# A change to a kernel

A Trainium2 kernel in raw Bass. Each change is traced through the code before it is run; then its result is given, and at the end why.

## The inputs

From the reference program:

~~~python
D_MODEL = 1024
BATCH = 1
SEQ = 256
DEPTH = 2
FOX_HEADS = 8
FOX_HEAD_DIM = 64
FOX_WIDTH = FOX_HEADS * FOX_HEAD_DIM
MLA_HEADS = 8
MLA_NOPE_DIM = 64
MLA_ROPE_DIM = 32
MLA_V_DIM = 64
MLA_WIDTH = MLA_HEADS * MLA_V_DIM
D_MIX = FOX_WIDTH + MLA_WIDTH
Q_LORA_RANK = 256
KV_LORA_RANK = 128
ROPE_THETA = 10000.0
IN_WIDTH = 3 * FOX_WIDTH + FOX_HEADS + Q_LORA_RANK + KV_LORA_RANK + MLA_ROPE_DIM
Q_BLOCK = 128
N_GROUPS = 8
EXPERTS_PER_GROUP = 4
N_EXPERTS = N_GROUPS * EXPERTS_PER_GROUP
TOP_K_IN_GROUP = 2
D_EXPERT = 256
EXPERT_BLOCK = 128
NORM_EPS = 1e-6
MIX_WIDTH = D_MODEL // 2
RET_HEAD_DIM = 128
RET_HEADS = MIX_WIDTH // RET_HEAD_DIM
RET_CHUNK = 128
ROPE_BASE = 10000.0
RWKV_HEAD_DIM = 64
RWKV_HEADS = MIX_WIDTH // RWKV_HEAD_DIM
DECAY_LORA = 64
AAA_LORA = 64
GATE_LORA = 128
CONV_WIDTH = 3
N_BRANCHES = 3
RET_COLS = 4 * MIX_WIDTH
RWKV_COLS = 3 * MIX_WIDTH + DECAY_LORA + AAA_LORA + GATE_LORA
CONV_COLS = 3 * MIX_WIDTH
N_GROUPS_2 = 4
TOP_K = 2
def setup_inputs(seed=0):
    out = dict(first_inputs(seed))
    for name, value in second_inputs(seed + 1).items():
        if name != "x":
            out[name + "_2"] = value
    return out
def setup_inputs(seed=0):
    import zlib
    import numpy as np
    out = dict(_drawn_inputs(seed))
    spreads = {}
    factors = {'q_norm': 2.889,
     'norm1_g_2': 3.206,
     'norm2_g_2': 3.994,
     'final_norm_g_2': 8.601,
     'b_ada_2': 2.672,
     'b_gate_2': 8.0,
     'ret_gn_g_2': 8.0,
     'rwkv_k_k_2': 17.804,
     'rwkv_gn_g_2': 29.979,
     'b_router_group_2': 22.755,
     'b_router_expert_2': 7.081}
    for name, (base, spread) in spreads.items():
        noise = np.random.default_rng([zlib.crc32(name.encode()), seed]).standard_normal(out[name].shape)
        drawn = base * np.exp(spread * noise) if base else spread * noise
        out[name] = __import__('jax').numpy.asarray(drawn.astype(out[name].dtype))
    for name, factor in factors.items():
        out[name] = (out[name] * factor).astype(out[name].dtype)
    return out
~~~

## The kernel

This version passes the check below. Parts that the changes do not touch are left out, as marked.

~~~python
from contextlib import ExitStack
import numpy as np
import concourse.bass as bass
from concourse import mybir
F32 = mybir.dt.float32
I32 = mybir.dt.int32
ALU = mybir.AluOpType
ACT = mybir.ActivationFunctionType
AX = mybir.AxisListType.X
P = 128
L = 2
T = 256
TT = T // P
# ... lines 14 to 21 left out
NE = 32
# ... lines 23 to 85 left out
R1_N, R2_N = NG1 + NE, NG2 + NE
# ... lines 87 to 92 left out
def build(nc, dram, out):
    ctx = ExitStack()
    with ctx:
# ... lines 96 to 119 left out
        arena = sb("arena", [P, 22016])
# ... lines 121 to 698 left out
        def head_rms_out(l, ada, extra_in):
# ... lines 700 to 705 left out
            nr1 = NG1 + NE
# ... lines 707 to 1624 left out
        QUAD = 4
        NQ = NE // QUAD
        ROUNDS = T // WIN
        ITEMS = NQ + 2 * T // WIN
        xtok = ar(0, TT, D)
        Xw = xnT[:, 0:4, :].rearrange("p a (b s) -> p (a b) s", s=P)
        Yw = xnT[:, 4:8, :].rearrange("p a t -> p (a t)")
# ... lines 1632 to 1634 left out
        gwT = ar(4096, T)
        rank_tab = ar(4352, ROUNDS * NE * TT)
        gate_tab = ar(4864, (NQ + 1) * QUAD * TT)
        extra = [ar(5632 + SLOT * i, SLOT) for i in range(4)]
        RANK_AT, GATE_AT, LOADS_AT, QUAD_AT, LAST_AT = (i * (ITEMS + 1) for i in range(5))
        def moe(tag, feed, n0, f, extra_in, early, ng, gain, shift, gate_col, after):
            epg = NE // ng
            nr = ng + NE
            ft = f // P
            shared = f < MW
            per_turn = 3 * QUAD * f // MW
            n_gu = QUAD if shared else 2 * QUAD
# ... lines 1647 to 1650 left out
            onehot_ready, low_gathered, high_gathered, low_taken, high_taken, silu_ready, hid_made, hid_turned, hidT_ready, gw_ready, gw_turned, gwT_ready, y1_done, y1_taken, y0_taken, sum_ready = (
                sem(f"{tag}_{n}") for n in ("onehot", "xlow", "xhigh", "xlowtaken", "xhightaken", "silu", "hid", "hidturned", "hidT", "gw", "gwturned", "gwT", "y1", "y1taken", "y0taken", "sum"))
# ... lines 1653 to 1667 left out
            z, zs, ez, sel = (ar(at + 200 + 64 * i, TT, NE) for i in range(4))
            v8 = ar(at + 520, TT, 8)
            d21 = ar(at + 540, TT, 1)
            count = ar(at + 560, NE)
            most, rounds, cum = (ar(at + 600 + 8 * i, NQ) for i in range(3))
            more = ar(at + 640, NQ, ROUNDS - 1)
            past = ar(at + 720, ITEMS + 1, NQ)
# ... lines 1675 to 1681 left out
            def items(eng):
                return eng.value_load(meta[0:1, 0:1], min_val=NQ, max_val=ITEMS)
# ... lines 1684 to 1687 left out
            with nc.Block() as block:
                @block.sync
                def _(sp):
# ... lines 1691 to 1702 left out
                    if per_turn == RING:
                        for q in range(1, NQ):
# ... lines 1705 to 1708 left out
                        past_end = sp.value_load(offs[0:1, LAST_AT + NQ - 1:LAST_AT + NQ], min_val=0, max_val=ITEMS * per_turn) + per_turn
                    else:
                        n_items = items(sp)
                        q = sp.value_load(offs[0:1, QUAD_AT + 1:QUAD_AT + 2], min_val=0, max_val=NQ - 1)
                        for n in range(per_turn):
                            sp.wait_ge(w_used(), per_turn + (n0 + n - RING + 1) - (held if n < RING else 0))
                            fetch(q, n)
                        with sp.Fori(2, n_items) as it:
                            q = sp.value_load(offs[0:1, bass.ds(QUAD_AT + it, 1)], min_val=0, max_val=NQ - 1)
                            for n in range(per_turn):
                                sp.wait_ge(w_used(), it * per_turn + (n0 + n - RING + 1))
                                fetch(q, n)
                        past_end = n_items * per_turn
                    if after:
                        ahead = first_chunks(*after)
                        for n in range(RING):
                            sp.wait_ge(w_used(), past_end + (n0 + n - RING + 1))
                            load_early(sp, n, place(r0 + n), *ahead[n])
                @block.tensor
                def _(pe):
                    def turn_tokens(t):
                        for i in range(2):
                            for k in range(4):
                                last = nc.tensor.transpose(bank[(6, 7, 0, 1)[2 * t + i]][:, P * k:P * k + P], hT[:, 4 * i + k, P * t:P * t + P], K("ident"))
                            last.then_inc(tok_turned, 1)
                    turn_tokens(0)
                    turn_tokens(1)
                    pe.wait_ge(sel_ready, 1)
                    tri = K("tri")
                    o = bank[5]
                    nc.tensor.matmul(o[:, 0:NE], tri[:, 0:P], sel[:, 0, :], start=True, stop=True)
                    nc.tensor.matmul(o[:, NE:2 * NE], K("ones"), sel[:, 0, :], start=True, stop=False)
                    nc.tensor.matmul(o[:, NE:2 * NE], tri[:, T + P:2 * T], sel[:, 1, :], start=False, stop=True)
                    for t in range(TT):
                        last = nc.tensor.matmul(o[:, 2 * NE:3 * NE], K("ones"), sel[:, t, :], start=t == 0, stop=t == TT - 1)
                    last.then_inc(rank_ready, 1)
                    def gather():
                        for d in range(KT):
                            for t in range(TT):
                                last = nc.tensor.matmul(gather_banks[d // 4][:, P * (d % 4):P * (d % 4) + P], xtok[:, t, P * d:P * d + P], onehot[:, t, :],
                                                        start=t == 0, stop=t == TT - 1)
                            if d == 3:
                                last.then_inc(low_gathered, 1)
                        last.then_inc(high_gathered, 1)
                    def combine(ready=None, ds=range(KT)):
                        for d in ds:
                            last = nc.tensor.matmul(bank[d // 2][:, T * (d % 2):T * (d % 2) + T], Yw[:, P * d:P * d + P], gwT, start=False, stop=ready is not None, skip_group_check=True)
                            if ready is not None and d % 2:
                                last.then_inc(ready, 1)
                    pe.wait_ge(tok_taken, 4)
                    for b in range(4):
                        nc.tensor.matmul(bank[b][:, 0:1], K("ones"), K("zeros"), start=True, stop=False, skip_group_check=True)
                    pe.wait_ge(onehot_ready, 1)
                    gather()
                    def item(it, more, first_item=False):
                        if first_item:
                            loads = 0
                        elif per_turn == RING:
                            loads = pe.value_load(offs[0:1, bass.ds(LOADS_AT + it, 1)], min_val=0, max_val=16 * NQ)
                        else:
                            loads = it * (16 * per_turn // RING)
                        def here(n):
                            if first_item and n >= kept:
                                pe.wait_ge(extra_in, 16 * extras)
                                return extra[spots[n - kept]]
                            if first_item and held:
                                pe.wait_ge(w_loaded((n0 + n) % RING), 16 * ((n0 + n) // RING + 1))
                                return ring[:, place(n0 + n), :]
                            pe.wait_ge(w_loaded(slot(n)), loads + 16 * ((r0 + n) // RING + 1))
                            return ring[:, place(r0 + n), :]
                        pe.wait_ge(low_taken, it + 1)
                        pe.wait_ge(y1_taken, it + 1)
                        for o, first in ((gate_bank, 0),) if shared else ((gate_bank, 0), (up_bank, QUAD)):
                            if first:
                                pe.wait_ge(y0_taken, it + 1)
                            for k in range(KT):
                                if k == 4 and first == 0:
                                    pe.wait_ge(high_taken, it + 1)
                                n = first + k // 2
                                if k % 2 == 0:
                                    w = here(n)
                                for e in range(QUAD):
                                    at = MW * (QUAD * (k % 2) + e)
                                    last = nc.tensor.matmul(o[rows(e), :], Xw[:, k, rows(e)], w[:, at:at + MW], start=k == 0, stop=k == KT - 1)
# ... lines 1793 to 1800 stand in the diff
                        pe.wait_ge(hid_made, it + 1)
                        for j in range(ft):
                            last = nc.tensor.transpose(gate_bank[:, P * j:P * j + P], hid[:, P * j:P * j + P], K("ident"))
                        last.then_inc(hid_turned, 1)
                        pe.wait_ge(gw_ready, it + 1)
                        for t in range(TT):
                            last = nc.tensor.transpose(y0_bank[:, P * t:P * t + P], gw[:, t, :], K("ident"))
                        last.then_inc(gw_turned, 1)
                        pe.wait_ge(hidT_ready, it + 1)
                        pe.wait_ge(gwT_ready, it + 2)
                        for j in range(ft):
                            n = n_gu + j
                            w = here(n)
                            for half, o in ((1, y1_bank), (0, y0_bank)):
                                for e in range(QUAD):
                                    at = D * e + MW * half
                                    last = nc.tensor.matmul(o[rows(e), :], hidT[:, j, rows(e)], w[:, at:at + MW], start=j == 0, stop=j == ft - 1)
                                if half == 1 and j == ft - 1:
                                    last.then_inc(y1_done, 1)
                            last.then_inc(w_used(), 1)
                    item(0, True, True)
                    pe.wait_ge(tables_ready, 1)
                    n_items = items(pe)
                    with pe.Fori(1, n_items - 1) as it:
                        item(it, True)
                    item(n_items - 1, False)
                    pe.wait_ge(y1_taken, n_items + 1)
                    combine(sum_ready, range(4, 8))
                    pe.wait_ge(y0_taken, n_items + 1)
                    combine(sum_ready, range(4))
                    norm_sums(pe, norms, bank[4], PAIRS)
                @block.scalar
                def _(act):
                    def take_token(i):
                        act.wait_ge(tok_turned, i + 1)
                        nc.scalar.activation(xtok[:, i // 2, MW * (i % 2):MW * (i % 2) + MW], bank[(6, 7, 0, 1)[i]][:, :], ACT.Copy, scale=root_tok[:, i // 2:i // 2 + 1]).then_inc(tok_taken, 1)
                    def take_low():
                        for d in range(4):
                            at_d = gather_banks[0][:, P * d:P * d + P]
                            if shift is None:
                                last = nc.scalar.activation(Xw[:, d, :], at_d, ACT.Copy, scale=gain[:, d:d + 1])
                            else:
                                last = nc.scalar.activation(Xw[:, d, :], at_d, ACT.Identity, scale=gain[:, d:d + 1], bias=shift[:, d:d + 1])
                        last.then_inc(low_taken, 1)
                    for i in range(4):
                        take_token(i)
                    nc.scalar.preload_act_table(ACT.Exp)
                    act.wait_ge(gs_ready, 1)
                    nc.scalar.activation(ge, gs, ACT.Exp).then_inc(ge_ready, 1)
                    act.wait_ge(zs_ready, 2)
                    nc.scalar.activation(ez, zs, ACT.Exp).then_inc(ze_ready, 1)
                    nc.scalar.activation(d21, d21, ACT.Exp).then_inc(ze_ready, 1)
                    act.wait_ge(tok_taken, 4)
                    nc.scalar.copy(spare[:, 0:1], K("zeros")).then_inc(y1_taken, 1)
                    act.wait_ge(low_gathered, 1)
                    take_low()
                    nc.scalar.preload_act_table(ACT.Silu)
                    def item(it, more):
                        used(act, it, QUAD - 1)
                        nc.scalar.activation(silu[:, 0:f], gate_bank[:, 0:f], ACT.Silu).then_inc(silu_ready, 1)
                        if more:
                            act.wait_ge(low_gathered, it + 2)
                            take_low()
                        act.wait_ge(hid_turned, it + 1)
                        nc.scalar.copy(hidT[:, 0:ft, :], gate_bank[:, 0:f].rearrange("p (j s) -> p j s", j=ft)).then_inc(hidT_ready, 1)
                        act.wait_ge(y1_done, it + 1)
                        nc.scalar.copy(Yw[:, MW:D], y1_bank[:, :]).then_inc(y1_taken, 1)
                    item(0, True)
                    act.wait_ge(tables_ready, 1)
                    n_items = items(act)
                    with act.Fori(1, n_items - 1) as it:
                        item(it, True)
                    item(n_items - 1, False)
# ... lines 1874 to 1882 stand in the diff
                        for n in range(EXTRA1):
                            pool.wait_ge(extra_in, 16 * extras)
                            pool.wait_ge(w_used(), last_item + (n0 + n + 1))
                            nc.gpsimd.tensor_copy(ring[:, place(r0 + n), :], extra[spots[n]]).then_inc(w_loaded(slot(n)), 16)
                @block.vector
                def _(dve):
                    then = step(dve, s_dve)
                    def slots_of(ranks):
                        return nc.vector.tensor_tensor(onehot.rearrange("p t (e s) -> p t e s", e=QUAD), iota.unsqueeze(1).unsqueeze(1).broadcast_to([P, TT, QUAD, WIN]),
                                                       ranks.rearrange("p (t e) -> p t e", t=TT).unsqueeze(3).broadcast_to([P, TT, QUAD, WIN]), ALU.is_equal).then_inc(onehot_ready, 1)
                    def weigh(gates):
                        return nc.vector.tensor_tensor(gw.rearrange("p t (e s) -> p t e s", e=QUAD), onehot.rearrange("p t (e s) -> p t e s", e=QUAD),
                                                       gates.rearrange("p (t e) -> p t e", t=TT).unsqueeze(3).broadcast_to([P, TT, QUAD, WIN]), ALU.mult).then_inc(gw_ready, 1)
                    def take_high():
                        for d in range(4, KT):
                            at_d = gather_banks[1][:, P * (d - 4):P * (d - 4) + P]
                            if shift is None:
                                last = nc.vector.tensor_scalar(Xw[:, d, :], at_d, gain[:, d:d + 1], None, ALU.mult)
                            else:
                                last = nc.vector.tensor_scalar(Xw[:, d, :], at_d, gain[:, d:d + 1], shift[:, d:d + 1], ALU.mult, ALU.add)
                        last.then_inc(high_taken, 1)
                    def by_quad(x):
                        return x.rearrange("p t (q e) -> p t q e", e=QUAD)
                    o = bank[4]
                    if shift is None:
                        then(nc.vector.tensor_tensor(lg, o[:, 0:TT * nr].rearrange("p (t n) -> p t n", t=TT), root_tok.unsqueeze(2).broadcast_to([P, TT, nr]), ALU.mult))
                    else:
                        for t in range(TT):
                            then(nc.vector.scalar_tensor_tensor(lg[:, t, :], o[:, nr * t:nr * t + nr], root_tok[:, t:t + 1], route_base, ALU.mult, ALU.add))
                    g, e = lg[:, :, 0:ng], lg[:, :, ng:nr]
                    then(nc.vector.tensor_reduce(gtop, g, AX, ALU.max))
                    nc.vector.tensor_tensor(gs, g, gtop.broadcast_to([P, TT, ng]), ALU.subtract).then_inc(gs_ready, 1)
                    dve.wait_ge(gs_ready, 1)
                    then(nc.vector.tensor_scalar(pen, gs, 0.0, -BIG, ALU.is_lt, ALU.mult))
                    then(nc.vector.tensor_tensor(z.rearrange("p t (g e) -> p t g e", g=ng), e.rearrange("p t (g e) -> p t g e", g=ng),
                                                 pen.unsqueeze(3).broadcast_to([P, TT, ng, epg]), ALU.add))
                    for t in range(TT):
                        then(nc.vector.max(v8[:, t, :], z[:, t, :]))
                    nc.vector.tensor_tensor(sel, z, v8[:, :, 1:2].broadcast_to([P, TT, NE]), ALU.is_ge).then_inc(sel_ready, 1)
                    nc.vector.tensor_tensor(zs, z, v8[:, :, 0:1].broadcast_to([P, TT, NE]), ALU.subtract).then_inc(zs_ready, 1)
                    nc.vector.tensor_tensor(d21, v8[:, :, 1:2], v8[:, :, 0:1], ALU.subtract).then_inc(zs_ready, 1)
                    dve.wait_ge(sel_ready, 1)
                    dve.wait_ge(rank_ready, 1)
                    then(nc.vector.tensor_tensor(rank_tab[:, 0:NE * TT].rearrange("p (q t e) -> p t q e", t=TT, e=QUAD), by_quad(bank[5][:, 0:2 * NE].rearrange("p (t e) -> p t e", t=TT)),
                                                 by_quad(sel), ALU.mult))
                    slots_of(rank_tab[:, 0:QUAD * TT])
                    nc.vector.tensor_copy(count, bank[5][:, 2 * NE:3 * NE]).then_inc(y0_taken, 1)
                    dve.wait_ge(ge_ready, 1)
                    then(nc.vector.tensor_reduce(gsum, ge, AX, ALU.add))
                    dve.wait_ge(ze_ready, 2)
                    then(nc.vector.scalar_tensor_tensor(coef, d21, 1.0, gsum, ALU.add, ALU.mult))
                    then(nc.vector.reciprocal(coef, coef))
                    then(nc.vector.tensor_tensor(ez, ez, coef.broadcast_to([P, TT, NE]), ALU.mult))
                    then(nc.vector.tensor_tensor(gate_tab[:, 0:NE * TT].rearrange("p (q t e) -> p t q e", t=TT, e=QUAD), by_quad(ez), by_quad(sel), ALU.mult))
                    dve.wait_ge(onehot_ready, 1)
                    weigh(gate_tab[:, 0:QUAD * TT])
                    dve.wait_ge(high_gathered, 1)
                    take_high()
                    dve.wait_ge(y0_taken, 1)
                    then(nc.vector.tensor_reduce(most, count.rearrange("p (q e) -> p q e", e=QUAD), AX, ALU.max))
                    then(nc.vector.tensor_scalar(most, most, 1.0 / WIN, None, ALU.mult))
                    then(nc.vector.tensor_tensor(more, most.unsqueeze(2).broadcast_to([P, NQ, ROUNDS - 1]), iota[:, 0:ROUNDS - 1].unsqueeze(1).broadcast_to([P, NQ, ROUNDS - 1]), ALU.is_gt))
                    then(nc.vector.tensor_reduce(rounds, more, AX, ALU.add))
                    then(nc.vector.tensor_scalar(rounds, rounds, 1.0, None, ALU.add))
                    then(nc.vector.tensor_tensor_scan(cum, K("ones")[:, 0:NQ], rounds, 0.0, ALU.mult, ALU.add))
                    then(nc.vector.tensor_tensor(past, iota[:, 0:ITEMS + 1].unsqueeze(2).broadcast_to([P, ITEMS + 1, NQ]), cum.unsqueeze(1).broadcast_to([P, ITEMS + 1, NQ]), ALU.is_gt))
                    then(nc.vector.tensor_reduce(quad_of, past, AX, ALU.add))
                    then(nc.vector.tensor_tensor(past, past, rounds.unsqueeze(1).broadcast_to([P, ITEMS + 1, NQ]), ALU.mult))
                    then(nc.vector.tensor_reduce(before_it, past, AX, ALU.add))
                    then(nc.vector.scalar_tensor_tensor(before_it, iota[:, 0:ITEMS + 1], -1.0, before_it, ALU.add, ALU.subtract))
                    nc.vector.tensor_scalar(offs[:, GATE_AT:GATE_AT + ITEMS + 1], quad_of, float(QUAD * TT), None, ALU.mult)
                    nc.vector.tensor_scalar(offs[:, LOADS_AT:LOADS_AT + ITEMS + 1], quad_of, 16.0, None, ALU.mult)
                    nc.vector.tensor_copy(offs[:, QUAD_AT:QUAD_AT + ITEMS + 1], quad_of)
                    nc.vector.tensor_scalar(offs[:, LAST_AT:LAST_AT + NQ], cum, -1.0, float(per_turn), ALU.add, ALU.mult)
                    nc.vector.tensor_copy(meta[:, 0:1], cum[:, NQ - 1:NQ])
                    then(nc.vector.tensor_scalar(quad_of, quad_of, float(QUAD * TT), None, ALU.mult))
                    for r in range(1, ROUNDS):
                        nc.vector.tensor_scalar(rank_tab[:, NE * TT * r:NE * TT * (r + 1)], rank_tab[:, 0:NE * TT], float(-WIN * r), None, ALU.add)
                    then(nc.vector.scalar_tensor_tensor(offs[:, RANK_AT:RANK_AT + ITEMS + 1], before_it, float(NE * TT), quad_of, ALU.mult, ALU.add))
                    nc.vector.memset(spare[:, 1:2], 0.0).then_inc(tables_ready, 1)
                    dve.wait_ge(tables_ready, 1)
                    def item(it, more):
                        if more:
                            dve.wait_ge(low_gathered, it + 1)
                            dve.wait_ge(high_gathered, it + 1)
                            dve.wait_ge(gw_ready, it + 1)
                            off = dve.value_load(offs[0:1, bass.ds(RANK_AT + it + 1, 1)], min_val=0, max_val=NE * TT * ROUNDS - QUAD * TT)
                            slots_of(rank_tab[:, bass.ds(off, QUAD * TT)])
                        dve.wait_ge(silu_ready, it + 1)
                        used(dve, it, n_gu - 1)
                        up_at = f if shared else 0
                        nc.vector.tensor_tensor(hid[:, 0:f], up_bank[:, up_at:up_at + f], silu[:, 0:f], ALU.mult).then_inc(hid_made, 1)
                        if more:
# ... lines 1976 to 1981 stand in the diff
                            dve.wait_ge(onehot_ready, it + 2)
                            weigh(gate_tab[:, bass.ds(off, QUAD * TT)])
                        used(dve, it, per_turn - 1)
                        nc.vector.tensor_copy(Yw[:, 0:MW], y0_bank[:, :]).then_inc(y0_taken, 1)
                    n_items = items(dve)
                    with dve.Fori(0, n_items - 1) as it:
                        item(it, True)
                    item(n_items - 1, False)
                    for i in range(KT):
                        d = 2 * PAIRS[i // 2] + i % 2
                        dve.wait_ge(sum_ready, i // 2 + 1)
                        y = bank[d // 2][:, T * (d % 2):T * (d % 2) + T]
                        if gate_col is None:
                            last = nc.vector.tensor_tensor(hT[:, d, :], hT[:, d, :], y, ALU.add)
                        else:
                            last = nc.vector.scalar_tensor_tensor(hT[:, d, :], y, gate_col[:, d:d + 1], hT[:, d, :], ALU.mult, ALU.add)
                        last.then_inc(norms[0], 1)
        def next_layer(last_used):
            now = sets[turn[0]]
            nums = sorted(s.num for s in layer_sems + now["loaded"] + [now["used"], now["vec_in"]])
            firsts = [n for n in nums if n - 1 not in nums]
            lasts = [n for n in nums if n + 1 not in nums]
            with nc.Block() as block:
                @block.sync
                def _(sp):
                    for a, b in zip(firsts, lasts):
                        sp.sem_clear(range(a, b + 1))
            turn[0] = 1 - turn[0]
            base[0] = place(last_used)
        def final_norm1():
            norms = norm_sems("nf")
            with nc.Block() as block:
                @block.scalar
                def _(act):
                    norm_squares(act, norms, bank[0])
                @block.tensor
                def _(pe):
                    norm_sums(pe, norms, bank[0])
                @block.vector
                def _(dve):
                    norm_scale(dve, norms[0], VG("final_norm"), hT)
        def store():
            scaled, stored = sem("nf2_scaled"), sem("out_stored")
            with nc.Block() as block:
                @block.vector
                def _(dve):
                    norm_scale(dve, scaled, VG("final_norm_g_2"), hT)
                @block.sync
                def _(sp):
                    for i in range(4):
                        sp.wait_ge(scaled, 2 * i + 2)
                        sp.dma_start(out[:, 2 * i:2 * i + 2, :], hT[:, 2 * i:2 * i + 2, :]).then_inc(stored, 16)
                    sp.wait_ge(stored, 64)
        setup()
        for l in range(L):
            with ExitStack() as stack:
                owners.append(stack)
                layer_sems.clear()
                ada = ada_sems()
                project1(l, ada)
                attention()
                extra_in = sem("extra_in")
                head_rms_out(l, ada, extra_in)
                moe("e1", lambda q, n: dram["w_exp1"][l, 6 * q + n], MOE1, F1, extra_in, (2,), NG1, gains[:, 1, :], None, None, (1, 1) if l + 1 < L else (2, 0))
                next_layer(MOE1)
                owners.pop()
        final_norm1()
        for l in range(L):
            with ExitStack() as stack:
                owners.append(stack)
                layer_sems.clear()
                project2(l)
                rwkv_solve()
                merge(l)
                extra_in = sem("extra_in")
                project_out2(l, extra_in)
                moe("e2", lambda q, n: dram["w_exp2"][l, q * 12 + n], MOE2, F2, extra_in, (0, 1, 3), NG2, gains[:, 1, :], mod[:, 24:32], mod[:, 40:48], (2, l + 1) if l + 1 < L else None)
                next_layer(MOE2 - EXTRA2)
                owners.pop()
        store()
# ... lines 2062 to 2120 left out
~~~

## The check

Each version is built for the chip and then run in the instruction-level simulator with its race detector on. The run must end, and the outputs must be finite and agree with the reference within bounds. A version can fail by a data race, a semaphore race, a deadlock, NaN or inf, wrong values, a read of memory that it has not written, or a refusal by the build. The simulator fills memory that was never written with NaN and refuses most reads of bytes that still belong to an earlier tile. The race detector takes semaphore waits and drains, with what follows from them, as order. Queue order serves between TensorE's matmuls and transposes, except in the row-tile case below; on another engine it does not order a compute instruction's write after an earlier compute instruction's read, whatever the distance. It also counts as data races, when nothing orders them, two engines on one PSUM bank and 32-partition quadrant, reads included; two matmuls from different row tiles of one tiling mode into one bank and quadrant; and two Pool instructions in which different Q7 cores both read or both write the same 16 partitions, the cores being counted from each operand's start partition. A wait on an engine's compute instruction covers its earlier compute instructions. Most reads of SBUF or PSUM bytes last written under another tensor's name are refused, padding included.

## Change 1, to the kernel above

~~~diff
--- before.py
+++ after.py
@@ -1793,8 +1793,9 @@
                                 if k % 2:
                                     last.then_inc(w_used(), 1)
                         pe.wait_ge(y0_taken, it + 1)
-                        pe.wait_ge(gwT_ready, it + 1)
-                        combine()
+                        if not first_item:
+                            pe.wait_ge(gwT_ready, it + 1)
+                            combine()
                         if more:
                             pe.wait_ge(onehot_ready, it + 2)
                             gather()
@@ -1874,9 +1875,7 @@
                     norm_squares(act, norms, bank[4], order=PAIRS)
                 @block.gpsimd
                 def _(pool):
-                    nc.gpsimd.memset(gate_tab[:, NE * TT:(NQ + 1) * QUAD * TT], 0.0)
-                    nc.gpsimd.memset(gwT, 0.0)
-                    nc.gpsimd.memset(Yw, 0.0).then_inc(gwT_ready, 1)
+                    nc.gpsimd.memset(gate_tab[:, NE * TT:(NQ + 1) * QUAD * TT], 0.0).then_inc(gwT_ready, 1)
                     if shared:
                         pool.wait_ge(tables_ready, 1)
                         last_item = pool.value_load(offs[0:1, LAST_AT:LAST_AT + 1], min_val=0, max_val=ITEMS * per_turn)
@@ -1976,6 +1975,7 @@
                             dve.wait_ge(high_gathered, it + 2)
                             take_high()
                         dve.wait_ge(gw_turned, it + 1)
+                        dve.wait_ge(gwT_ready, it + 1)
                         nc.vector.tensor_copy(gwT, y0_bank[:, 0:T]).then_inc(gwT_ready, 1)
                         if more:
                             off = dve.value_load(offs[0:1, bass.ds(GATE_AT + it + 1, 1)], min_val=0, max_val=NE * TT)
~~~

### Trace

1. The hunks, in order.
- TensorE `item`: for `first_item` both `pe.wait_ge(gwT_ready, it + 1)` and `combine()` disappear. This touches banks 0-3, `Yw`, `gwT` and `gwT_ready`.
- Pool: the memsets of `gwT` and `Yw` go, and the increment of `gwT_ready` moves to the memset of `gate_tab[:, 64:72]`.
- VectorE `item`: `dve.wait_ge(gwT_ready, it + 1)` is added before the copy into `gwT`.

2. Which trips still combine? `item(0, True, True)` skips. The `Fori(1, n_items - 1)` trips and `item(n_items - 1, False)` have `first_item=False`. Combine in trip `it` adds item `it-1`. With n_items = 8, trips 1 to 7 add items 0 to 6, and the tail adds item 7. The old trip-0 combine added the product of two zeroed operands. No contribution is lost, and n_items is at least NQ = 8.

3. What do banks 0-3 hold when trip 1 arrives with `start=False`? The opening `matmul(bank[b][:, 0:1], K("ones"), K("zeros"), start=True...)` clears the bits of each whole bank. K("ones") has 128 columns if all four quadrants are meant; the earlier `K("ones")` matmuls write all rows of `o[:, NE:2 * NE]`, so it does. Column 0 becomes 0 with its bit set, while columns 1 to 511 keep stale data with clear bits. The PSUM page of the Trainium skill says a matmul without `first_mm` overwrites where the bit is clear and adds where it is set. Trip 1 therefore overwrites columns 1-511 and adds onto 0 in column 0. The d-even matmul covers columns 0-255 and d-odd 256-511, which are disjoint, so stale contents never enter the sum.

4. Could something between the opening and trip 1 set bits in banks 0-3? Those banks already had to keep sums over every item, so per-item outputs there would conflict with the accumulation from trip 1 on as well. The token transposes into banks 0 and 1 precede the clear, and `tok_taken >= 4` orders ScalarE's reads before it. The names of the working banks are assigned in lines left out; the printed accumulation fixes only that they are elsewhere.

5. Who writes `Yw` before its first read? ScalarE's item 0 writes `Yw[:, MW:D]` and raises `y1_taken` from 1 to 2. VectorE's item 0 writes `Yw[:, 0:MW]` and raises `y0_taken` from 1 to 2. TensorE in trip 1 waits `y1_taken >= 2` and `y0_taken >= 2` before combining. Together they fill all 1024 columns, on 128 partitions each. Covered in full.

6. Who writes `gwT` first? VectorE's item 0 copies `y0_bank[:, 0:T]`, all 256 columns, after `gw_turned >= 1`. The two 128-column transposes fill that source. Trip 1 waits `gwT_ready >= 2`, which needs both increments.

7. Can different increments meet one `gwT_ready` wait? Pool gives 1. VectorE item 0 waits for >= 1 and then gives 2. Before that, VectorE cannot increment, so the 1 is Pool's alone. TensorE's item 0 first waits for `it + 2` = 2, with Pool's increment ordered ahead of VectorE's. Item 1: VectorE waits 2, its own, and gives 3. Item 7: it waits 8 and gives 9, and TensorE waits 9. Without the new wait, the two increments would have been unordered; the added line settles that.

8. Does the moved increment close a cycle? Pool's memset waits for nothing, and VectorE's own prior increments satisfy later waits. TensorE raises `gw_turned` before it waits for `gwT_ready >= 2`. No cycle forms.

9. Is the `gate_tab` tail ordered against VectorE? The table write covers 0:64, and the first `weigh` reads 0:8. The dynamic `weigh` in item 0 and after comes behind the new wait, so even a conservative reading of offset 64 is ordered after the memset. The memset is now the increment's own instruction.

10. Were later writes relying on the removed combine or wait? `gwT` in trip `it` is overwritten after `gw_turned`, which TensorE raises after its combine. `Yw` is overwritten after `y1_done` or `used(dve, it, per_turn - 1)`, both later in TensorE's program. In trip 0 there is no reader, and the memset writer is gone too. `gather()` in item 0 still follows `low_taken`, `high_taken`, `y0_taken >= 1` and `onehot_ready >= 2`. The y0-bank transposes keep their `y0_taken` wait as well.

11. Weighing: no fault was met. The riskiest new access is the first `start=False` combine landing in trip 1 on stale PSUM. The opening `start=True` matmul on each of banks 0-3 closes it, with `y1_taken`, `y0_taken` and `gwT_ready >= 2` ordering its operands. The forecast is a pass.

Verdict before the run: it passes the check (chance of passing: 93 in 100).

### Result

The version passed the check. It also gave the right result on a Trainium2 chip.

## Why change 1 passed

A near version failed with a data race:

~~~text
RaceCondition: Single-core race (core 0)
WRITE(arena) without proper synchronization with prior op WRITE(arena) which is Pool instruction #41, but this WRITE is only synchronized with Pool instructions through #39.
Prior Instruction I-1994 :  PL Memset out=[dt.float32@arena_set+4096:[[22016, 128], [1, 256]]] mode=Const constant=0 
Current Instruction I-2160 : DVE TensorCopy wait:S[e1_gwturned]>=R[DVE_tmp_2120] out=[dt.float32@arena_set+4096:[[22016, 128], [1, 256]]] in=[dt.float32@bank5_set:[[512, 128], [1, 256]]]  update:S[e1_gwT]++1
~~~

From that version to this one:

~~~diff
--- before.py
+++ after.py
@@ -1876,7 +1876,5 @@
                 @block.gpsimd
                 def _(pool):
-                    nc.gpsimd.memset(gate_tab[:, NE * TT:(NQ + 1) * QUAD * TT], 0.0)
-                    nc.gpsimd.memset(gwT, 0.0)
-                    nc.gpsimd.memset(Yw, 0.0).then_inc(gwT_ready, 1)
+                    nc.gpsimd.memset(gate_tab[:, NE * TT:(NQ + 1) * QUAD * TT], 0.0).then_inc(gwT_ready, 1)
                     if shared:
                         pool.wait_ge(tables_ready, 1)
@@ -1978,4 +1976,5 @@
                             take_high()
                         dve.wait_ge(gw_turned, it + 1)
+                        dve.wait_ge(gwT_ready, it + 1)
                         nc.vector.tensor_copy(gwT, y0_bank[:, 0:T]).then_inc(gwT_ready, 1)
                         if more:
~~~

Dropping trip 0's `combine()` is sound: `Yw` and `gwT` were zero then, and the opening `start=True` matmuls cleared the bits of banks 0-3, so trip 1 overwrites stale columns and adds onto 0 in column 0.

The fragile place is `gwT_ready`. In the passing kernel TensorE waited for Pool's increment before `combine()` and only later raised `gw_turned`. VectorE's wait on `gw_turned` thus also ordered its copy after Pool's memsets. Skipping that first wait breaks this chain.

The near version keeps `nc.gpsimd.memset(gwT, 0.0)` without a VectorE wait. Its message names exactly this pair: I-1994, the Pool memset at arena+4096 (`gwT = ar(4096, T)`), and I-2160, the VectorE copy from bank 5, which waits only on `e1_gwturned`. Item 0's writes of `Yw` by ScalarE and VectorE were not exposed in the same way: they follow `y1_done` and the last `w_used()`, which TensorE raises after its wait for `gwT_ready >= 2`, and that value needs Pool's increment as well as VectorE's.

This version removes both memsets. `dve.wait_ge(gwT_ready, it + 1)` orders the copy's increment and the later dynamic `weigh` after Pool's remaining `gate_tab` memset.

The rule comes from the check and the message: two engines' writes to the same bytes need a semaphore chain.

The trace in hindsight. The forecast was right. Step 7 decided it, with step 6: Pool gives 1, VectorE waits for 1 and gives 2, and item 7 of 8 waits for 8 and gives 9. Step 3 closed the PSUM risk. 

Step 3 took the 128-column width of `K("ones")` from its use in the rank matmuls. Step 4 rested on left-out bank assignments, though the message confirms bank 5 for `y0_bank`. The simulator and chip passes settle both doubts for the tested inputs.

The trace noted the removed memset writers in step 10, but did not spell out that TensorE's dropped wait had carried Pool's order to VectorE through `gw_turned`. Step 7 saw only the increments' side of it.

To carry over. When a first trip loses a wait on one engine, list the writes that this wait ordered for other engines through later semaphores, and check that each such writer is gone or is waited for, directly or through another semaphore chain. Where the dropped work was the first accumulation, check that the bank's bits are still cleared before the next one.
